# A change to a kernel

A Trainium2 kernel in Tile. Each change is traced through the code before it is run; then its result is given, and at the end why.

## The inputs

From the reference program:

~~~python
D_MODEL = 1024
BATCH = 1
SEQ = 1024
DEPTH = 1
MIX_WIDTH = 2 * D_MODEL
SSD_WIDTH = MIX_WIDTH // 2
SSD_HEAD_DIM = 64
SSD_HEADS = SSD_WIDTH // SSD_HEAD_DIM
SSD_GROUPS = 2
SSD_HEADS_PER_GROUP = SSD_HEADS // SSD_GROUPS
SSD_STATE = 128
SSD_CONV = 4
SSD_CHUNK = 128
SSD_CONV_DIM = SSD_WIDTH + 2 * SSD_GROUPS * SSD_STATE
HGRN_WIDTH = MIX_WIDTH // 4
HGRN_HEAD_DIM = 128
HGRN_HEADS = HGRN_WIDTH // HGRN_HEAD_DIM
HGRN_CHUNK = 64
S5_WIDTH = MIX_WIDTH - SSD_WIDTH - HGRN_WIDTH
S5_GROUP_SIZE = 16
S5_GROUPS = S5_WIDTH // S5_GROUP_SIZE
S5_STATE = 64
S5_MIN_NEG = 1e-4
IN_COLS = SSD_WIDTH + SSD_CONV_DIM + SSD_HEADS + 4 * HGRN_WIDTH + 2 * S5_WIDTH
EPS = 1e-6
kernel_name = "hybrid_ssd_hgrn2_s5_parallel_heads"
_first_inputs = setup_inputs
_narrow_inputs = setup_inputs
~~~

The reference program's inputs, by name, type and shape:

~~~text
x: float32 [1, 1024, 1024]
pre_norm_w: float32 [1, 1024]
post_norm_w: float32 [1, 1024]
w_in: float32 [1, 1024, 5648]
w_out: float32 [1, 2048, 1024]
ssd_conv_w: float32 [1, 4, 1536]
ssd_conv_b: float32 [1, 1536]
ssd_dt_bias: float32 [1, 16]
ssd_a_log: float32 [1, 16]
ssd_d: float32 [1, 16]
ssd_norm_w: float32 [1, 1024]
hgrn_lower_bounds: float32 [1, 512]
hgrn_norm_w: float32 [1, 512]
s5_lambda_re: float32 [1, 32, 64]
s5_lambda_im: float32 [1, 32, 64]
s5_log_step: float32 [1, 32]
s5_b_re: float32 [1, 32, 64, 16]
s5_b_im: float32 [1, 32, 64, 16]
s5_c_re: float32 [1, 32, 16, 64]
s5_c_im: float32 [1, 32, 16, 64]
s5_d: float32 [1, 512]
s5_glu_w: float32 [1, 512, 1024]
s5_glu_b: float32 [1, 1024]
s5_norm_w: float32 [1, 512]
~~~

## The kernel

This version passes the check below. Parts that the changes do not touch are left out, as marked.

~~~python
from contextlib import ExitStack
import concourse.bass as bass
import concourse.tile as tile
from concourse import mybir
from concourse._compat import with_exitstack
F32 = mybir.dt.float32
F32R = mybir.dt.float32r
I32 = mybir.dt.int32
U8 = mybir.dt.uint8
AF = mybir.ActivationFunctionType
ALU = mybir.AluOpType
DRAM = bass.MemoryType.DRAM
PSUM = bass.MemoryType.PSUM
P = 128
D = 1024
L = 1024
KD = D // P
NCH = L // P
EPS = 1e-6
NEG = -3.0e38
Z0, X0, Q0, F0, I0, G0, U0, S0 = 0, 8, 20, 24, 28, 32, 36, 40
HALF = 512
@with_exitstack
def trunk(ctx: ExitStack, tc: tile.TileContext, a: dict, out: bass.AP, dbg=None):
    nc = tc.nc
    V, A, G, T = nc.vector, nc.scalar, nc.gpsimd, nc.tensor
    WQ = nc.scalar
    cst = ctx.enter_context(tc.tile_pool(name="cst", bufs=1))
    sml = ctx.enter_context(tc.tile_pool(name="sml", bufs=2))
    arena = ctx.enter_context(tc.tile_pool(name="arena", bufs=1))
    psum = ctx.enter_context(tc.tile_pool(name="psum", bufs=1, space=PSUM))
    dr = ctx.enter_context(tc.tile_pool(name="dr", bufs=1, space=DRAM))
    pools, home = {}, {}
    def stock(kind, n, cols, dt, pool=arena, tag=None):
        pools.setdefault(kind, [])
        for i in range(n):
            nm = f"{tag or kind}{i}"
            t = pool.tile([P, cols], dt, tag=nm, name=nm)
            home[t.tensor.name] = (kind, t)
            pools[kind].append(t)
# ... lines 41 to 44 left out
    stock("h", NHLF, HALF, F32)
    def get(kind):
        return pools[kind].pop(0)
    def free(*ts_):
        for t in ts_:
            kind, t0 = home[t.tensor.name]
            pools[kind].append(t0)
    phase = ExitStack()
    stock("m", NM, L, F32, phase.enter_context(tc.tile_pool(name="early", bufs=1)))
    banks = {"p": [psum.tile([P, HALF], F32, tag=f"p{i}", name=f"p{i}") for i in range(NPJ)],
             "c": [psum.tile([P, HALF], F32, tag=f"c{i}", name=f"c{i}") for i in range(8 - NPJ)]}
    def ring(kind):
        t = banks[kind].pop(0)
        banks[kind].append(t)
        return t
    def slot():
        return get("m")
    def half():
        return get("h")
    def bank():
        return ring("c")
    def tt(eng, o, x, y, op):
        eng.tensor_tensor(out=o, in0=x, in1=y, op=op)
    def mul(eng, o, x, y):
        eng.tensor_tensor(out=o, in0=x, in1=y, op=ALU.mult)
    def add(eng, o, x, y):
        eng.tensor_tensor(out=o, in0=x, in1=y, op=ALU.add)
    def sub(eng, o, x, y):
        eng.tensor_tensor(out=o, in0=x, in1=y, op=ALU.subtract)
    def ts(eng, o, x, s1, op0, s2=None, op1=None):
        if s2 is None:
            eng.tensor_scalar(out=o, in0=x, scalar1=s1, scalar2=None, op0=op0)
        else:
            eng.tensor_scalar(out=o, in0=x, scalar1=s1, scalar2=s2, op0=op0, op1=op1)
    def stt(o, x, s, y, op0, op1):
        V.scalar_tensor_tensor(out=o, in0=x, scalar=s, in1=y, op0=op0, op1=op1)
    def act(o, x, f, **kw):
        A.activation(out=o, in_=x, func=f, **kw)
    def split(x, hi, lo, eng=None):
        act(hi, x, AF.Copy)
        sub(eng or G, lo, x, hi.bitcast(F32))
    def mm3(o, lh, ll, rh, rl, start, stop):
        T.matmul(o, lh, rh, start=start, stop=False)
        T.matmul(o, lh, rl, start=False, stop=False)
        T.matmul(o, ll, rh, start=False, stop=stop)
    def load_const(name, shape, dt=F32, src=None):
        t = cst.tile(shape, dt, tag=name, name=name)
        nc.sync.dma_start(t, a[name] if src is None else src)
        return t
    def rsqrt(o, v, n, width):
        yt, wt, zt = half(), half(), half()
        y, w, z = yt[:, :n], wt[:, :n], zt[:, :n]
        ts(V, w, v, 1.0 / width, ALU.mult, EPS, ALU.add)
        act(y, w, AF.Abs_reciprocal_sqrt)
        mul(G, z, y, y)
        stt(z, z, -0.5, w, ALU.mult, ALU.mult)
        stt(o, z, 1.5, y, ALU.add, ALU.mult)
        free(yt, wt, zt)
    def c3(x, c=4):
        return x.rearrange("p (c l) -> p c l", c=c)
    def tp3(x):
        return x.rearrange("p (j c) -> p c j", j=8)
    HS = [slice(0, HALF), slice(HALF, L)]
    with tc.high_priority(offset=2 * PRI):
        prew = load_const("pre_w", [P, KD])
    ones = cst.tile([P, P], F32, tag="ones", name="ones")
    V.memset(ones, 1.0)
    warm = cst.tile([P, 1], F32, tag="warm", name="warm")
    A.copy(warm, ones[:, 0:1])
    rsb = cst.tile([P, L], F32, tag="rsb", name="rsb")
    hh, hl, xs = [], [], []
    def begin(ms):
        wr = [get("w") for m in ms]
        for w, m in zip(wr, ms):
            WQ.dma_start(w[:, HS[0]], a["w_in"][m][:, HS[0]])
        for k in range(KD):
            xs.append(slot())
            if k == 0:
                for n in range(2):
                    nc.sync.dma_start(xs[k][:, HS[n]], a["xT"][k][:, HS[n]])
            else:
                nc.sync.dma_start(xs[k], a["xT"][k])
            if k == 3:
# ... lines 128 to 172 left out
    lmask = cst.tile([P, 6, 64], U8, tag="lmask", name="lmask")
    lm = slot()
    nc.sync.dma_start(lm[:, 0:6 * 64], a["lmask"])
    V.tensor_copy(out=lmask.rearrange("p v l -> p (v l)"), in_=lm[:, 0:6 * 64])
    free(lm)
    pmask = load_const("pmask", [P, 2, 64])
    cmask = load_const("cmask", [P, P])
    lbr = load_const("lb", [P, 4])
    def weights(src):
        wr = get("w")
        with tc.high_priority(offset=PRI):
            WQ.dma_start(wr, src)
        out_ = []
        for hf in range(2):
            wh, wl = get("v"), get("v")
            with tc.high_priority(offset=PRI):
                split(wr[:, HS[hf]], wh, wl)
            out_.append((wh, wl))
        free(wr)
        return out_
# ... lines 193 to 205 left out
    def proj_tile(m, kind="m"):
        t = get(kind)
        project(m, lambda ps, n: mul(V, t[:, HS[n]], ps, rsb[:, HS[n]]))
        return t
    def proj_perm(m, kind="x"):
        t = get(kind)
        project(m, lambda ps, n: mul(V, tp3(t)[:, n * 64:(n + 1) * 64, :], ps.rearrange("p (c j) -> p c j", j=8),
                                     rsb[:, HS[n]].rearrange("p (c j) -> p c j", j=8)))
        return t
    def scratch(name, shape):
        return dr.tile(shape, F32, name=name)
# ... lines 217 to 223 left out
    kx_d = [scratch(f"kx{b}", [15 * 16, P]) for b in range(4)]
# ... lines 225 to 227 left out
    ym_d = scratch("ym_d", [NCH, P, D])
    def stage_u(b):
        t = proj_perm(U0 + b)
        nc.sync.dma_start(us_d[b], t.rearrange("p (j c) -> p j c", j=8))
        free(t)
    def stage_g(b):
        t = proj_tile(G0 + b, "x")
        act(t, t, AF.Silu)
        nc.sync.dma_start(gs_d[:, :, b, :].rearrange("c p l -> p c l"), c3(t, NCH))
        free(t)
    def stage_gt(b):
        t = proj_tile(S0 + b, "x")
        act(t, t, AF.Silu)
        nc.sync.dma_start(gt_d[b], t)
        free(t)
    def stage_z(b):
        t = proj_tile(Z0 + b, "x")
        act(t, t, AF.Silu)
        nc.sync.dma_start(zc_d[:, :, b, :].rearrange("c p l -> p c l"), c3(t, NCH))
        free(t)
    cw = load_const("conv_w", [P, 12, 4])
    cb = load_const("conv_b", [P, 12])
    def stage_xbc(i):
        x = proj_tile(X0 + i, "x")
        y = get("x")
        act(y, x, AF.Identity, scale=cw[:, i, 3:4], bias=cb[:, i:i + 1])
        for s in range(1, 4):
            stt(y[:, s:], x[:, :L - s], cw[:, i, 3 - s:4 - s], y[:, s:], ALU.mult, ALU.add)
        act(y, y, AF.Silu)
        nc.sync.dma_start(xc_d[:, :, i, :].rearrange("c p l -> p c l"), c3(y, NCH))
        if dbg is not None:
            nc.sync.dma_start(dbg["xc"][i], y)
        free(x, y)
    lbt = cst.tile([P, 4], F32, tag="lbt", name="lbt")
    lbm = cst.tile([P, 4], F32, tag="lbm", name="lbm")
    sub(V, lbt, lbr, lbr)
    act(lbt, lbt, AF.Exp)
    V.reciprocal(out=lbm, in_=lbt)
    mul(V, lbm, lbt, lbm)
    sub(V, lbt, lbm, lbm)
    ts(V, lbm, lbt, -1.0, ALU.mult, 1.0, ALU.add)
    def value(hd):
        t = proj_tile(I0 + hd)
        v = slot()
        for hf in range(2):
            ps = bank()
            for c in range(4):
                i = hf * 4 + c
                T.transpose(ps[:, c * P:(c + 1) * P], t[:, i * P:(i + 1) * P], ident)
            A.copy(v[:, HS[hf]], ps)
        free(t)
        return c3(v, NCH)
    def hgrn_prep(hd, f, q):
        k = slot()
        act(k, f, AF.Sigmoid, scale=-1.0)
        act(f, f, AF.Sigmoid)
        ts(V, f, f, lbm[:, hd:hd + 1], ALU.mult, lbt[:, hd:hd + 1], ALU.add)
        ts(V, k, k, lbm[:, hd:hd + 1], ALU.mult)
        act(q, q, AF.Silu)
        return f, k, q
    def hgrn_core(hd, f, k, q, v):
        qp, at, tots = slot(), slot(), slot()
        mul(V, qp, q, f)
        def halves(x, h):
            return x.rearrange("p (n t h) -> p n t h", t=2, h=h)
        def product(qq, evac):
            for hf in range(2):
                ps = bank()
                for c in range(4):
                    s = slice((hf * 4 + c) * P, (hf * 4 + c + 1) * P)
                    T.matmul(ps[:, c * P:(c + 1) * P], k[:, s], qq[:, s], start=True, stop=True)
                evac(ps, at[:, HS[hf]])
        def own(t):
            def f(ps, o):
                c2 = [x.rearrange("p (c n t) -> p c n t", c=4, t=2)[:, :, :, t] for x in (o, ps)]
                mul(V, *c2, pmask[:, t:t + 1].to_broadcast([P, 4, 64]))
            return f
        def across(lvl, h):
            def f(ps, o):
                out_ = o.rearrange("p (c n t h) -> p c n t h", c=4, t=2, h=h)[:, :, :, 1, :]
                if h == 2:
                    data = ps.rearrange("p (c n h t) -> p c n h t", c=4, t=2, h=h)[:, :, :, :, 0]
                else:
                    data = ps.rearrange("p (c n t h) -> p c n t h", c=4, t=2, h=h)[:, :, :, 1, :]
                m = lmask[:, lvl].rearrange("p (n h) -> p n h", h=h)
                V.copy_predicated(out=out_, mask=m.unsqueeze(1).to_broadcast([P, 4, 64 // h, h]), data=data)
            return f
        product(q, own(0))
        tot, off, lvl = f, 0, 0
# ... lines 317 to 321 left out
                def both(ps, o):
                    own(1)(ps, o)
                    across(0, 2)(ps, o)
# ... lines 325 to 337 left out
        kt = slot()
# ... lines 339 to 383 left out
    def wout(k, kind, nw, raw="q"):
        wr = get(raw)
        nc.sync.dma_start(wr, a["w_out"][k])
        wh, wl = get(kind), get(kind)
        act(wh, wr, AF.Copy, scale=nw)
        stt(wl, wr, nw, wh.bitcast(F32), ALU.mult, ALU.subtract)
        free(wr)
        return wh, wl
    NG = 8
    sp = {}
    def s5_params():
        tmp_t = slot()
        cols = [tmp_t[:, 32 * i:32 * i + 32] for i in range(32)]
        def c(name):
            if name in ("s5cr", "s5cis", "s5mag8", "s5uc", "s5us"):
                return cst.tile([P, 32], F32, tag=name, name=name)
            return cols.pop(0)
# ... lines 401 to 404 left out
        step, ang, mag = c("s5step"), c("s5ang"), c("s5mag")
# ... lines 406 to 412 left out
        RND = 12582912.0
        ts(V, n, ang, 0.6366197723675814, ALU.mult, RND, ALU.add)
        ts(V, n, n, RND, ALU.subtract)
        stt(r, n, -1.5703125, ang, ALU.mult, ALU.add)
        stt(r, n, -4.8351287841796875e-4, r, ALU.mult, ALU.add)
        stt(r, n, -3.138557740044467e-07, r, ALU.mult, ALU.add)
        mul(V, t0, r, r)
        ts(V, s, t0, 2.718311493989822e-6, ALU.mult, -1.9839334836096632e-4, ALU.add)
        mul(V, s, s, t0)
        stt(s, s, 8.333329385889463e-3, t0, ALU.add, ALU.mult)
        stt(s, s, -1.6666666641626524e-1, t0, ALU.add, ALU.mult)
        stt(s, s, 1.0, r, ALU.add, ALU.mult)
        ts(V, co, t0, 2.439044879627741e-5, ALU.mult, -1.388676377460993e-3, ALU.add)
        mul(V, co, co, t0)
        stt(co, co, 4.16666233237390631894e-2, t0, ALU.add, ALU.mult)
        stt(co, co, -4.99999997251031003120e-1, t0, ALU.add, ALU.mult)
        ts(V, co, co, 1.0, ALU.add)
        ts(V, q, n, 0.25, ALU.mult, RND, ALU.add)
        ts(V, q, q, RND, ALU.subtract)
        stt(q, q, -4.0, n, ALU.mult, ALU.add)
        stt(t0, q, -1.0, q, ALU.mult, ALU.max)
        ts(V, t1, t0, -1.0, ALU.mult, 1.0, ALU.add)
        ts(V, t0, t0, -1.0, ALU.mult, 2.0, ALU.add)
        mul(V, t0, t0, q)
        cosn, sinn = c("s5cos"), c("s5sin")
        mul(V, cosn, t1, co)
        mul(V, n, t0, s)
        sub(V, cosn, cosn, n)
        mul(V, sinn, t0, co)
        mul(V, n, t1, s)
        add(V, sinn, sinn, n)
        pw_re = cst.tile([P, 9, 32], F32, tag="pw_re", name="pw_re")
        pw_im = cst.tile([P, 9, 32], F32, tag="pw_im", name="pw_im")
# ... lines 446 to 453 left out
        V.reciprocal(out=den, in_=den)
        ts(V, t1, pw_re[:, 7], 1.0, ALU.subtract)
        mul(V, cr, t1, lr)
        mul(V, t0, pw_im[:, 7], lim)
# ... lines 458 to 460 left out
        mul(V, t0, t1, lim)
        sub(V, ci, ci, t0)
        mul(V, ci, ci, den)
        cis = c("s5cis")
        ts(V, cis, ci, sg, ALU.mult)
        def cmul(orr, oi, ar, ai, br, bi):
            mul(V, orr, ar, br)
            mul(V, t0, ai, bi)
            sub(V, orr, orr, t0)
            mul(V, oi, ar, bi)
            mul(V, t0, ai, br)
            add(V, oi, oi, t0)
# ... lines 473 to 483 left out
        free(tmp_t)
        sp.update(pr=pw_re, pi=pw_im, cr=cr, cis=cis, mag8=mag8, uc=uc, us=us, sg=sg)
        sp["dm"] = load_const("s5_dm", [P, 16])
        sp["dc"] = load_const("s5_dc", [P, 32])
    def g3(x):
        return x.rearrange("p (g c) -> p g c", g=NG)
    def s5_mats(b):
        gs = slice(b * NG, (b + 1) * NG)
        def gb(x):
            return x[:, gs].unsqueeze(2).to_broadcast([P, NG, 16])
        raw = slot()
        rv = raw[:, 0:512].rearrange("p (i g h) -> p i g h", i=4, g=NG)
        nc.sync.dma_start(rv, a["s5_bc"][:, :, gs, :])
        b1, b2, t0 = [raw[:, i * P:(i + 1) * P].rearrange("p (g h) -> p g h", g=NG) for i in range(4, 7)]
        mul(V, b1, rv[:, 0], gb(sp["cr"]))
        mul(V, t0, rv[:, 1], gb(sp["cis"]))
        sub(V, b1, b1, t0)
        mul(V, b2, rv[:, 1], gb(sp["cr"]))
        mul(V, t0, rv[:, 0], gb(sp["cis"]))
        add(V, b2, b2, t0)
        ts(V, b2, b2, sp["sg"], ALU.mult, -1.0, ALU.mult)
        c1, c2 = rv[:, 2], rv[:, 3]
        ts(V, c1, c1, sp["sg"], ALU.mult)
        ts(V, c2, c2, -1.0, ALU.mult)
        w, v1, ta, tb = slot(), slot(), slot(), slot()
        def g4(x):
            return x.rearrange("p (g i h) -> p g i h", g=NG, i=8)
        def combine(o, x, y, k, op):
            for t, z, pw, eng in ((ta, x, sp["pr"], V), (tb, y, sp["pi"], G)):
                mul(eng, g4(t), z.unsqueeze(2).to_broadcast([P, NG, 8, 16]),
                    pw[:, k:k + 8, gs].rearrange("p i g -> p g i").unsqueeze(3).to_broadcast([P, NG, 8, 16]))
            tt(V, o, ta, tb, op)
        combine(w, b1, b2, 1, ALU.add)
        combine(v1, c1, c2, 0, ALU.add)
        free(ta, tb)
        wg = g3(w)
        kp = bank()
        for g in range(NG):
            T.matmul(kp[:, g * 16:(g + 1) * 16], wg[:, g], c1[:, g], start=True, stop=True)
        kt = sml.tile([P, NG, 16], F32, tag="s5kt", name="s5kt")
        mul(V, kt, sp["dm"].unsqueeze(1).to_broadcast([P, NG, 16]), gb(sp["dc"]))
        add(V, kt, kt, kp[:, 0:P].rearrange("p (g h) -> p g h", g=NG))
        free(raw)
        nc.sync.dma_start(kx_d[b][0:P], kt.rearrange("p g h -> p (g h)"))
        tm = slot()
        kd = kx_d[b]
        nc.sync.dma_start(tm.rearrange("p (r x) -> p r x", r=8),
                          bass.AP(kd.tensor, kd.offset, [[P, P], [16 * P, 8], [1, P]]))
        tq = slot()
        A.copy(tq.rearrange("p (g r h) -> p r g h", r=8, g=NG), tm.rearrange("p (r g h) -> p r g h", r=8, g=NG))
        free(tm)
        e1 = slot()
        for hf in range(2):
            ps = bank()
            for g in range(4):
                T.transpose(ps[:, g * P:(g + 1) * P], wg[:, hf * 4 + g], ident)
            A.copy(e1[:, HS[hf]], ps)
        free(w)
        return tq, v1, e1
    def s5_tables(b):
        ct, st, tmp = slot(), slot(), slot()
        cv, sv = g3(ct), g3(st)
        G.memset(cv[:, :, 0:1], 1.0)
        G.memset(sv[:, :, 0:1], 0.0)
        ph = sml.tile([P, 7, NG], F32, tag="s5ph", name="s5ph")
        pr, pi = ph[:, 5], ph[:, 6]
        for hf in range(2):
            rows = slice(hf * 64, hf * 64 + 64)
            gs = slice((b + hf) * NG, (b + hf + 1) * NG)
            V.tensor_copy(out=pr[rows], in_=sp["uc"][rows, gs])
            V.tensor_copy(out=pi[rows], in_=sp["us"][rows, gs])
        V.tensor_copy(out=cv[:, :, 1:2], in_=pr.unsqueeze(2))
        V.tensor_copy(out=sv[:, :, 1:2], in_=pi.unsqueeze(2))
        n, i = 2, 0
        while n < P:
            nr, ni, sq = ph[:, 2 * i], ph[:, 2 * i + 1], ph[:, 4]
            mul(V, nr, pr, pr)
            mul(V, sq, pi, pi)
            sub(V, nr, nr, sq)
            stt(ni, pr, 2.0, pi, ALU.mult, ALU.mult)
            pr, pi, i = nr, ni, 1 - i
            br = pr.unsqueeze(2).to_broadcast([P, NG, n])
            bi = pi.unsqueeze(2).to_broadcast([P, NG, n])
            tx = tmp[:, 0:NG * n].rearrange("p (g n) -> p g n", g=NG)
            ty = tmp[:, HALF:HALF + NG * n].rearrange("p (g n) -> p g n", g=NG)
            mul(G, tx, sv[:, :, 0:n], bi)
            mul(G, ty, cv[:, :, 0:n], bi)
            mul(V, cv[:, :, n:2 * n], cv[:, :, 0:n], br)
            sub(V, cv[:, :, n:2 * n], cv[:, :, n:2 * n], tx)
            mul(V, sv[:, :, n:2 * n], sv[:, :, 0:n], br)
            add(V, sv[:, :, n:2 * n], sv[:, :, n:2 * n], ty)
            n *= 2
        free(tmp)
        for i, t in enumerate((ct, st)):
            for hf in range(2):
                nc.sync.dma_start(tb_d[b + hf, i], t[hf * 64:hf * 64 + 64])
        free(ct, st)
    def s5_core(b, mats):
        tq, v1, e1 = mats
        RE, IM = slice(0, 64), slice(64, P)
        ct, st = slot(), slot()
        for i, t in enumerate((ct, st)):
            for hf in range(2):
                nc.sync.dma_start(t[hf * 64:hf * 64 + 64], tb_d[b, i])
        gs = slice(b * NG, (b + 1) * NG)
        u = slot()
        uv = g3(u)
        for j in range(8):
            nc.sync.dma_start(
                uv[j * 16:(j + 1) * 16], us_d[b][:, j, :].rearrange("(g h) c -> h g c", h=16))
        r = slot()
        for hf in range(2):
            s = HS[hf]
            p1 = bank()
            for g in range(4):
                i = hf * 4 + g
                T.matmul(p1[:, g * P:(g + 1) * P], g3(e1)[:, i], uv[:, i], start=True, stop=True)
            tx = half()
            mul(V, tx, p1, ct[:, s])
            mul(V, r[RE, s], p1[IM], st[IM, s])
            stt(r[IM, s], p1[RE], -1.0, st[RE, s], ALU.mult, ALU.mult)
            add(G, r[:, s], r[:, s], tx)
            free(tx)
        free(e1)
        rv = g3(r)
        for g in range(NG):
            V.tensor_tensor_scan(out=rv[:, g], data0=sp["mag8"][:, b * NG + g:b * NG + g + 1].to_broadcast([P, P]),
                                 data1=rv[:, g], initial=0.0, op0=ALU.mult, op1=ALU.add)
        pr, pi = slot(), slot()
        for o in (pr, pi):
            G.memset(g3(o)[:, :, 0:1], 0.0)
        before, rest = slice(0, P - 1), slice(1, P)
        mul(G, g3(pi)[IM, :, rest], g3(st)[RE, :, before], rv[RE, :, before])
        mul(V, g3(pr)[:, :, rest], g3(ct)[:, :, before], rv[:, :, before])
        stt(g3(pi)[RE, :, rest], g3(st)[IM, :, before], -1.0, rv[IM, :, before], ALU.mult, ALU.mult)
        add(V, pr, pr, pi)
        free(ct, st, r, pi)
        y = slot()
        for hf in range(2):
            ps = bank()
            for g in range(4):
                i = hf * 4 + g
                o = ps[:, g * P:(g + 1) * P]
                T.matmul(o, g3(tq)[:, i], uv[:, i], start=True, stop=False)
                T.matmul(o, g3(v1)[:, i], g3(pr)[:, i], start=False, stop=True)
            act(y[:, HS[hf]], ps, AF.Gelu_apprx_tanh)
        for j in range(8):
            r0 = (7 - j) * 16
            A.dma_start(
                ys_d[b][:, j, :].rearrange("(g h) c -> h g c", h=16), g3(y)[r0:r0 + 16])
        free(tq, v1, u, pr, y)
    def s5_outputs():
        ys = []
        for b in range(4):
            yh, yl = get("s"), get("s")
            for hf in range(2):
                yt = half()
                nc.sync.dma_start(yt.rearrange("p (j c) -> p j c", j=4), ys_d[b][:, hf * 4:hf * 4 + 4, :])
                split(yt, yh[:, HS[hf]], yl[:, HS[hf]], V)
                free(yt)
            ys.append((yh, yl))
        return ys
    def s5_glu(ys):
        gb = load_const("glu_b", [P, 8])
        tot, rs = [half(), half()], [half(), half()]
        w = []
        for m in range(4):
            wr = get("q")
            nc.sync.dma_start(wr, a["glu_w"][m])
            wh, wl = get("s"), get("s")
            split(wr, wh, wl, V)
            free(wr)
            w.append((c3(wh, 8), c3(wl, 8)))
        for m in range(4):
            o = get("g")
            nc.sync.dma_start(o, gt_d[m])
            ov = o.rearrange("p (c j) -> p j c", j=8)
            wh, wl = w[m]
            for n in range(2):
                pg, pv = bank(), bank()
                for ps, i in ((pg, 1), (pv, 0)):
                    for k in range(4):
                        mm3(ps, wh[:, i * 4 + k], wl[:, i * 4 + k], ys[k][0][:, HS[n]], ys[k][1][:, HS[n]],
                            k == 0, k == 3)
                sg = half()
                act(sg, pg, AF.Sigmoid, bias=gb[:, 4 + m:5 + m])
                stt(sg, pv, gb[:, m:m + 1], sg, ALU.add, ALU.mult)
                on = ov[:, n * 4:n * 4 + 4, :]
                mul(V, on, on, sg.rearrange("p (j c) -> p j c", j=4))
                free(sg)
            for n in range(2):
                if m == 0:
                    act(tot[n], o[:, HS[n]], AF.Square)
                else:
                    sq = half()
                    act(sq, o[:, HS[n]], AF.Square)
                    add(G, tot[n], tot[n], sq)
                    free(sq)
            if dbg is not None:
                nc.sync.dma_start(dbg["s5"][m], o)
            nc.sync.dma_start(sm_d[:, :, m, :].rearrange("c p l -> p c l"), c3(o, NCH))
            free(o)
        for n in range(2):
            ps = bank()
            T.matmul(ps, ones, tot[n], start=True, stop=True)
            rsqrt(rs[n], ps, HALF, 512)
        for x in ys + w:
            free(*x)
        free(*tot)
        return rs
    sd = {}
    def ssd_dt():
        wd = cst.tile([P, KD, 16], F32, tag="wd", name="wd")
        nc.sync.dma_start(wd, a["w_dt"])
        wh = cst.tile([P, KD, 16], F32R, tag="wdh", name="wdh")
        wl = cst.tile([P, KD, 16], F32R, tag="wdl", name="wdl")
        split(wd, wh, wl)
        bias = load_const("dt_bias", [P, 16])
        alog = load_const("a_log", [P, 16])
        aneg = cst.tile([P, 16], F32, tag="aneg", name="aneg")
        act(aneg, alog, AF.Exp)
        ts(V, aneg, aneg, -1.0, ALU.mult)
        raw_t = slot()
        raw = raw_t[:16]
        for n in range(2):
            ps = ring("p")
            s = slice(n * HALF, (n + 1) * HALF)
            for k in range(KD):
                mm3(ps[:16], wh[:, k], wl[:, k], hh[k][:, s], hl[k][:, s], k == 0, k == KD - 1)
            mul(V, raw[:, s], ps[:16], rsb[:16, s])
        pt = bank()
        for c in range(NCH):
            T.transpose(pt[:, c * 16:(c + 1) * 16], raw[:, c * P:(c + 1) * P], ident[:16, :16])
        tmp_t = slot()
        cols = [tmp_t[:, P * i:P * i + P].rearrange("p (c h) -> p c h", h=16) for i in range(8)]
        def c(name):
            if name in ("dtv", "acol"):
                return cst.tile([P, NCH, 16], F32, tag=name, name=name)
            return cols.pop(0)
        x, e, z, z2, s = c("dt"), c("dte"), c("dtz"), c("dtz2"), c("dts")
        add(V, x, pt[:, 0:P].rearrange("p (c h) -> p c h", h=16), bias.unsqueeze(1).to_broadcast([P, NCH, 16]))
        stt(e, x, -1.0, x, ALU.mult, ALU.max)
        act(e, e, AF.Exp, scale=-1.0)
        ts(V, z, e, 2.0, ALU.add)
        V.reciprocal(out=z, in_=z)
        mul(V, z, e, z)
        mul(V, z2, z, z)
        ts(V, s, z2, 1.0 / 17, ALU.mult, 1.0 / 15, ALU.add)
        mul(V, s, s, z2)
        for d in (13, 11, 9, 7, 5, 3):
            stt(s, s, 1.0 / d, z2, ALU.add, ALU.mult)
        stt(s, s, 1.0, z, ALU.add, ALU.mult)
        ts(V, x, x, 0.0, ALU.max)
        dt = c("dtv")
        stt(dt, s, 2.0, x, ALU.mult, ALU.add)
        da = c("dta")
        mul(V, da, dt, aneg.unsqueeze(1).to_broadcast([P, NCH, 16]))
        free(raw_t)
        dat_t, one_t = slot(), slot()
        dat, one = dat_t[:16], one_t[:16]
        G.memset(one, 1.0)
        G.memset(one.rearrange("p (c l) -> p c l", l=P)[:, :, 0:1], 0.0)
        for n in range(2):
            ps = bank()
            for i in range(4):
                T.transpose(ps[:16, i * P:(i + 1) * P], da[:, n * 4 + i], ident)
            A.copy(dat[:, n * HALF:(n + 1) * HALF], ps[:16])
        V.tensor_tensor_scan(out=dat, data0=one, data1=dat, initial=0.0, op0=ALU.mult, op1=ALU.add)
        free(one_t)
        nc.sync.dma_start(ac_d, dat)
        pt = bank()
        for i in range(NCH):
            T.transpose(pt[:, i * 16:(i + 1) * 16], dat[:, i * P:(i + 1) * P], ident[:16, :16])
        ac = c("acol")
        V.tensor_copy(out=ac, in_=pt[:, 0:P].rearrange("p (c h) -> p c h", h=16))
        free(dat_t, tmp_t)
        sd.update(dt=dt, ac=ac)
    def ssd_chunk(c, prev, dsk):
        dt, ac = sd["dt"], sd["ac"]
        xc, bct = slot(), half()
        bc = c3(bct)
        nc.sync.dma_start(xc, xc_d[c, :, 0:8, :].rearrange("p i l -> p (i l)"))
        nc.sync.dma_start(bc, xc_d[c, :, 8:12, :])
        y = slot()
        yv, xv = c3(y, 8), c3(xc, 8)
        last = c == NCH - 1
        new = None if last else slot()
        for g in range(2):
            h0 = g * 8
            rb, seg = slot(), slot()
            rv, sv = c3(rb, 8), c3(seg, 8)
            nc.sync.dma_start(rv, bass.AP(ac_d.tensor, ac_d.offset + h0 * L + c * P, [[0, P], [L, 8], [1, P]]))
            acol = ac[:, c, h0:h0 + 8]
            dtc = dt[:, c, h0:h0 + 8]
            bt, ct = bc[:, g], bc[:, 2 + g]
            gcol = HS[g]
            for h in range(8):
                stt(sv[:, h], rv[:, h], acol[:, h:h + 1], cmask, ALU.subtract, ALU.min)
            act(seg, seg, AF.Exp)
            sps = bank()
            T.matmul(sps[:, 0:P], bt, ct, start=True, stop=True)
            T.transpose(sps[:, P:2 * P], bt, ident)
            mul(V, sv, sv, sps[:, 0:P].unsqueeze(1).to_broadcast([P, 8, P]))
            xp = bank()
            for i in range(4):
                T.transpose(xp[:, i * P:(i + 1) * P], xv[:, g * 4 + i], ident)
            xdt = half()
            xd = c3(xdt, 8)
            mul(V, xd, c3(xp, 8), dtc.unsqueeze(2).to_broadcast([P, 8, 64]))
            if not last:
                btt = sml.tile([P, P], F32, tag="btt", name="btt")
                A.copy(btt, sps[:, P:2 * P])
                de = sml.tile([P, 8], F32, tag="de", name="de")
                sub(V, de.unsqueeze(2), rv[:, :, P - 1:P], acol.unsqueeze(2))
                act(de, de, AF.Exp)
                xet = half()
                mul(G, c3(xet, 8), xd, de.unsqueeze(2).to_broadcast([P, 8, 64]))
                stp = bank()
                T.matmul(stp, btt, xet, start=True, stop=True)
                free(xet)
                if c == 0:
                    A.copy(new[:, gcol], stp)
                else:
                    nv = c3(new[:, gcol], 8)
                    dc = sml.tile([P, 8], F32, tag="dc", name="dc")
                    act(dc.unsqueeze(2), rv[:, :, P - 1:P], AF.Exp)
                    mul(G, nv, c3(prev[:, gcol], 8), dc.unsqueeze(2).to_broadcast([P, 8, 64]))
                    add(V, new[:, gcol], new[:, gcol], stp)
            if c > 0:
                act(rb, rb, AF.Exp)
                mul(G, rv, rv, ct.unsqueeze(1).to_broadcast([P, 8, P]))
            yp = bank()
            for h in range(8):
                o = yp[(h % 2) * 64:(h % 2) * 64 + 64, (h // 2) * P:(h // 2 + 1) * P]
                T.matmul(o, xd[:, h], sv[:, h], start=True, stop=(c == 0))
                if c > 0:
                    T.matmul(o, prev[:, (h0 + h) * 64:(h0 + h + 1) * 64], rv[:, h], start=False, stop=True)
            free(rb, seg, xdt)
            for i in range(4):
                b = g * 4 + i
                stt(yv[:, b], xv[:, b], dsk[:, b:b + 1], yp[:, i * P:(i + 1) * P], ALU.mult, ALU.add)
        free(xc, bct)
        if prev is not None:
            free(prev)
        nc.sync.dma_start(ym_d[c], y)
        free(y)
        return new
    def ssd_gate(c, y):
        nc.sync.dma_start(y, ym_d[c])
        pss = bank()
        sq = half()
        for g in range(2):
            zc = half()
            nc.sync.dma_start(c3(zc), zc_d[c, :, g * 4:g * 4 + 4, :])
            mul(V, y[:, HS[g]], y[:, HS[g]], zc)
            act(zc, y[:, HS[g]], AF.Square)
            add(G, zc[:, 0:2 * P], zc[:, 0:2 * P], zc[:, 2 * P:])
            add(G, sq[:, g * P:(g + 1) * P], zc[:, 0:P], zc[:, P:2 * P])
            free(zc)
        T.matmul(pss[:, 0:2 * P], ones, sq[:, 0:2 * P], start=True, stop=True)
        rst = sq
        rs = c3(rst)
        rsqrt(rst[:, 0:2 * P], pss[:, 0:2 * P], 2 * P, 512)
        yg = y.rearrange("p (g b l) -> p g b l", g=2, b=4)
        mul(V, yg, yg, rs[:, 0:2].unsqueeze(2).to_broadcast([P, 2, 4, P]))
        free(rst)
        if dbg is not None:
            nc.sync.dma_start(dbg["ssd"][c], y)
    def out_prep(c, rs5, kind):
        y, hs = get(kind), get(kind)
        ssd_gate(c, y)
        sm = hs[:, HS[1]]
        nc.sync.dma_start(c3(sm), sm_d[c])
        mul(G, c3(sm), c3(sm), c3(rs5[c // 4])[:, c % 4:c % 4 + 1].to_broadcast([P, 4, P]))
        return y, hs
    def out_gate(c, hs):
        hm, g = hs[:, HS[0]], half()
        nc.sync.dma_start(c3(hm), hm_d[c])
        nc.sync.dma_start(c3(g), gs_d[c])
        mul(G, hm, hm, g)
        free(g)
    def out_final(c, y, hs, w, postw):
        ps = [ring("p"), ring("p")]
        ms = sml.tile([P, 5], F32, tag="ms", name="ms")
        for i, (src, k0) in enumerate(((hs[:, HS[1]], 12), (y[:, HS[0]], 0), (y[:, HS[1]], 4), (hs[:, HS[0]], 8))):
            mh, ml = get("v"), get("v")
            split(src, mh, ml, V)
            for n in range(2):
                for k in range(4):
                    wh, wl = w[k0 + k]
                    mm3(ps[n], c3(mh)[:, k], c3(ml)[:, k], wh[:, HS[n]], wl[:, HS[n]],
                        i == 0 and k == 0, i == 3 and k == 3)
            free(mh, ml)
        free(y, hs)
        xr, o = get("x"), get("x")
        nc.sync.dma_start(xr, a["x"][c * P:(c + 1) * P, :])
        for n in range(2):
            A.copy(o[:, HS[n]], ps[n])
            act(ps[n], ps[n], AF.Square, accum_out=ms[:, 3 + n:4 + n])
        add(V, ms[:, 0:1], ms[:, 3:4], ms[:, 4:5])
        ts(V, ms[:, 0:1], ms[:, 0:1], 1.0 / D, ALU.mult, EPS, ALU.add)
        act(ms[:, 1:2], ms[:, 0:1], AF.Abs_reciprocal_sqrt)
        mul(V, ms[:, 2:3], ms[:, 1:2], ms[:, 1:2])
        stt(ms[:, 2:3], ms[:, 2:3], -0.5, ms[:, 0:1], ALU.mult, ALU.mult)
        stt(ms[:, 3:4], ms[:, 2:3], 1.5, ms[:, 1:2], ALU.add, ALU.mult)
        stt(o, o, ms[:, 3:4], postw, ALU.mult, ALU.mult)
        add(G, o, o, xr)
        nc.sync.dma_start(out[c * P:(c + 1) * P, :], o)
        free(xr, o)
    fill = [(stage_u, i) for i in range(4)] + [(ssd_dt, None)] + [(stage_xbc, i) for i in range(12)]
    fill += [(stage_gt, i) for i in range(4)] + [(stage_z, i) for i in range(8)] + [(stage_g, i) for i in range(4)]
    def filler(n):
        for _ in range(n):
            if fill:
                f, i = fill.pop(0)
                f(*[] if i is None else [i])
    for hd in range(4):
        f, q = first if hd == 0 else (proj_tile(F0 + hd), proj_tile(Q0 + hd))
        v = value(hd)
        hgrn_core(hd, *hgrn_prep(hd, f, q), v)
        if hd == 0:
            s5_params()
            zt = half()
            G.memset(zt[:, 0:P], 0.0)
            for b in range(4):
                nc.sync.dma_start(kx_d[b][P:P + 112], zt[0:112, 0:P])
            free(zt)
        filler(FILL[hd])
    for b in range(4):
        if b % 2 == 0:
            s5_tables(b)
        s5_core(b, s5_mats(b))
        filler(FILL[4 + b])
    filler(len(fill) - 16)
    dsk = load_const("ssd_d", [P, 8])
    mixw = load_const("mix_w", [P, 16])
    prev = None
    for c in range(NCH):
        prev = ssd_chunk(c, prev, dsk)
    filler(4)
    for _ in range(2):
        t = get("x")
        home[t.tensor.name] = ("g", t)
        pools.setdefault("g", []).append(t)
    phase.close()
    late = ctx.enter_context(tc.tile_pool(name="late", bufs=1, reuse_waits="tile"))
    stock("s", 16, L, F32R, late)
    stock("q", NM - 17, L, F32, late)
    postw = late.tile([P, D], F32, tag="postw", name="postw")
    nc.sync.dma_start(postw, a["post_w"].to_broadcast([P, D]))
    rs5 = s5_glu(s5_outputs())
    w = {k: wout(k, "s", mixw[:, k:k + 1]) for k in range(8, 16)}
    filler(8)
    nxt = out_prep(0, rs5, "g")
    filler(4)
    for t in zip(hh, hl):
        free(*t)
    for k in range(8):
        w[k] = wout(k, "r", mixw[:, k:k + 1], "wqw"[k % 3])
    for kind in ("w", "q"):
        for t in pools.pop(kind):
            home[t.tensor.name] = ("x", t)
            pools["x"].append(t)
    pools["g"] = pools["x"]
    out_gate(0, nxt[1])
    for c in range(NCH):
        cur = nxt
        if c < NCH - 1:
            nxt = out_prep(c + 1, rs5, "x")
            out_gate(c + 1, nxt[1])
        out_final(c, *cur, w, postw)
PRI = 3000
FILL = (2, 3, 4, 4, 4, 0, 0, 0)
NM, NX, NW, NR, NV, NHLF, NPJ = 18, 4, 2, 16, 8, 8, 4
def layout(i):
    import numpy as np
    c = np.ascontiguousarray
    f = lambda n: np.asarray(i[n])
    w = f("w_in")[0]
    cols = [(0, 1024), (1024, 2560), (2576, 5648)]
    wk = w.reshape(KD, P, -1)
    w_in = np.concatenate([wk[:, :, lo:hi] for lo, hi in cols], axis=2)
    w_in = w_in.reshape(KD, P, -1, P).transpose(2, 1, 0, 3).reshape(-1, P, KD * P)
    w_dt = wk[:, :, 2560:2576].transpose(1, 0, 2)
    col = lambda v, n: v.reshape(n, P).T
    two = lambda v: np.concatenate([v, v], axis=0)
    bre, bim = f("s5_b_re")[0].transpose(1, 0, 2), f("s5_b_im")[0].transpose(1, 0, 2)
    cre, cim = f("s5_c_re")[0].transpose(2, 0, 1), f("s5_c_im")[0].transpose(2, 0, 1)
    bc = np.stack([np.concatenate([bre, bim]), np.concatenate([bim, bre]),
                   np.concatenate([cre, cim]), np.concatenate([cim, cre])], axis=1)
    glu = f("s5_glu_w")[0].reshape(4, P, 2, 4, P).transpose(3, 1, 2, 0, 4).reshape(4, P, 1024)
    s_, l_ = np.arange(P)[:, None], np.arange(P)[None, :]
    lm = []
    for j in range(1, 7):
        h = 1 << j
        m = (s_ // (2 * h) == l_ // (2 * h)) & (s_ % (2 * h) < h)
        lm.append(m[:, l_[0] % (2 * h) >= h])
    pm = np.stack([s_ == l_[:, 0::2], s_ // 2 == l_[:, 1::2] // 2], axis=1)
    dm = np.zeros((P, 16), np.float32)
    dm[112:, :] = np.eye(16, dtype=np.float32)
    sign = np.concatenate([np.ones((64, 1)), -np.ones((64, 1))]).astype(np.float32)
    d = {
        "x": f("x")[0],
        "xT": f("x")[0].T.reshape(KD, P, L),
        "pre_w": col(f("pre_norm_w")[0], KD),
        "w_in": w_in, "w_dt": w_dt,
        "w_out": f("w_out")[0].reshape(16, P, D),
        "post_w": f("post_norm_w"),
        "conv_w": f("ssd_conv_w")[0].reshape(4, 12, P).transpose(2, 1, 0),
        "conv_b": col(f("ssd_conv_b")[0], 12),
        "dt_bias": np.broadcast_to(f("ssd_dt_bias"), (P, 16)),
        "a_log": np.broadcast_to(f("ssd_a_log"), (P, 16)),
        "ssd_d": col(np.repeat(f("ssd_d")[0], 64), 8),
        "mix_w": col(np.concatenate([f("ssd_norm_w")[0], f("hgrn_norm_w")[0], f("s5_norm_w")[0]]), 16),
        "lb": col(f("hgrn_lower_bounds")[0], 4),
        "lam_re": two(f("s5_lambda_re")[0].T), "lam_im": two(f("s5_lambda_im")[0].T),
        "log_step": np.broadcast_to(f("s5_log_step"), (P, 32)),
        "s5_bc": bc,
        "s5_dc": np.tile(f("s5_d")[0].reshape(32, 16).T, (8, 1)),
        "glu_w": glu, "glu_b": col(f("s5_glu_b")[0], 8),
        "ident": np.eye(P, dtype=np.float32),
        "lmask": np.concatenate(lm, axis=1).astype(np.float32), "pmask": pm.astype(np.float32),
        "cmask": np.where(l_ >= s_, np.float32(0), np.float32(NEG)).astype(np.float32),
        "s5_dm": dm, "ri_sign": sign,
    }
    return {k: c(v) for k, v in d.items()}
def kernel(**inputs):
    import concourse.bacc as bacc
    from concourse.bass_utils import run_bass_kernel_spmd
    arrays = layout(inputs)
    nc = bacc.Bacc("TRN2", target_bir_lowering=False, num_devices=1)
    aps = {k: nc.dram_tensor(f"in_{k}", v.shape, mybir.dt.from_np(v.dtype), kind="ExternalInput").ap()
           for k, v in arrays.items()}
    out = nc.dram_tensor("out_x", (L, D), F32, kind="ExternalOutput").ap()
    with tile.TileContext(nc) as tc:
        trunk(tc, aps, out)
    r = run_bass_kernel_spmd(nc, [{f"in_{k}": v for k, v in arrays.items()}], core_ids=[0])
    return r.results[0]["out_x"].reshape(1, L, D)
~~~

## The check

Each version is built for the chip and then run in the instruction-level simulator with its race detector on. The run must end, and the outputs must be finite and agree with the reference within bounds. A version can fail by a data race, a semaphore race, a deadlock, NaN or inf, wrong values, a read of memory that it has not written, or a refusal by the build. The simulator fills memory that was never written with NaN and refuses most reads of bytes that still belong to an earlier tile. Tile gives a tile its slot at its first write; tiles of one tag take their slots in the order in which the code first writes them, while other ready work may be reordered; a deadlock over slots is found when the kernel is built. The race detector takes semaphore waits and drains, with what follows from them, as order. Queue order serves between TensorE's matmuls and transposes, except in the row-tile case below; on another engine it does not order a compute instruction's write after an earlier compute instruction's read, whatever the distance. It also counts as data races, when nothing orders them, two engines on one PSUM bank and 32-partition quadrant, reads included; two matmuls from different row tiles of one tiling mode into one bank and quadrant; and two Pool instructions in which different Q7 cores both read or both write the same 16 partitions, the cores being counted from each operand's start partition. A wait on an engine's compute instruction covers its earlier compute instructions. Most reads of SBUF or PSUM bytes last written under another tensor's name are refused, padding included.

## Change 1, to the kernel above

~~~diff
--- before.py
+++ after.py
@@ -17,7 +17,6 @@
 KD = D // P
 NCH = L // P
 EPS = 1e-6
-NEG = -3.0e38
 Z0, X0, Q0, F0, I0, G0, U0, S0 = 0, 8, 20, 24, 28, 32, 36, 40
 HALF = 512
 @with_exitstack
@@ -520,11 +519,13 @@
         kp = bank()
         for g in range(NG):
             T.matmul(kp[:, g * 16:(g + 1) * 16], wg[:, g], c1[:, g], start=True, stop=True)
-        kt = sml.tile([P, NG, 16], F32, tag="s5kt", name="s5kt")
+        kth = half()
+        kt = kth[:, 0:P].rearrange("p (g h) -> p g h", g=NG)
         mul(V, kt, sp["dm"].unsqueeze(1).to_broadcast([P, NG, 16]), gb(sp["dc"]))
         add(V, kt, kt, kp[:, 0:P].rearrange("p (g h) -> p g h", g=NG))
         free(raw)
-        nc.sync.dma_start(kx_d[b][0:P], kt.rearrange("p g h -> p (g h)"))
+        nc.sync.dma_start(kx_d[b][0:P], kth[:, 0:P])
+        free(kth)
         tm = slot()
         kd = kx_d[b]
         nc.sync.dma_start(tm.rearrange("p (r x) -> p r x", r=8),
@@ -778,12 +779,14 @@
             bt, ct = bc[:, g], bc[:, 2 + g]
             gcol = HS[g]
             for h in range(8):
-                stt(sv[:, h], rv[:, h], acol[:, h:h + 1], cmask, ALU.subtract, ALU.min)
-            act(seg, seg, AF.Exp)
+                act(sv[:, h], rv[:, h], AF.Relu, scale=-1.0, bias=acol[:, h:h + 1])
+            act(seg, seg, AF.Exp, scale=-1.0)
             sps = bank()
             T.matmul(sps[:, 0:P], bt, ct, start=True, stop=True)
             T.transpose(sps[:, P:2 * P], bt, ident)
-            mul(V, sv, sv, sps[:, 0:P].unsqueeze(1).to_broadcast([P, 8, P]))
+            sc = sml.tile([P, P], F32, tag="sc", name="sc")
+            mul(V, sc, sps[:, 0:P], cmask)
+            mul(V, sv, sv, sc.unsqueeze(1).to_broadcast([P, 8, P]))
             xp = bank()
             for i in range(4):
                 T.transpose(xp[:, i * P:(i + 1) * P], xv[:, g * 4 + i], ident)
@@ -810,18 +813,25 @@
                     mul(G, nv, c3(prev[:, gcol], 8), dc.unsqueeze(2).to_broadcast([P, 8, 64]))
                     add(V, new[:, gcol], new[:, gcol], stp)
             if c > 0:
-                act(rb, rb, AF.Exp)
-                mul(G, rv, rv, ct.unsqueeze(1).to_broadcast([P, 8, P]))
+                off, e = bank(), half()
+                for i in range(4):
+                    T.matmul(off[:, i * P:(i + 1) * P], prev[:, (h0 + 2 * i) * 64:(h0 + 2 * i + 2) * 64], ct,
+                             start=True, stop=True)
+                for t in range(2):
+                    rows = slice(t * 64, t * 64 + 64)
+                    act(c3(e)[rows], rb.rearrange("p (i t l) -> p i t l", i=4, t=2)[rows, :, t, :], AF.Exp)
+                mul(V, e, off, e)
             yp = bank()
             for h in range(8):
                 o = yp[(h % 2) * 64:(h % 2) * 64 + 64, (h // 2) * P:(h // 2 + 1) * P]
-                T.matmul(o, xd[:, h], sv[:, h], start=True, stop=(c == 0))
-                if c > 0:
-                    T.matmul(o, prev[:, (h0 + h) * 64:(h0 + h + 1) * 64], rv[:, h], start=False, stop=True)
+                T.matmul(o, xd[:, h], sv[:, h], start=True, stop=True)
             free(rb, seg, xdt)
             for i in range(4):
                 b = g * 4 + i
                 stt(yv[:, b], xv[:, b], dsk[:, b:b + 1], yp[:, i * P:(i + 1) * P], ALU.mult, ALU.add)
+            if c > 0:
+                add(G, y[:, gcol], y[:, gcol], e)
+                free(e)
         free(xc, bct)
         if prev is not None:
             free(prev)
@@ -890,17 +900,11 @@
         add(G, o, o, xr)
         nc.sync.dma_start(out[c * P:(c + 1) * P, :], o)
         free(xr, o)
-    fill = [(stage_u, i) for i in range(4)] + [(ssd_dt, None)] + [(stage_xbc, i) for i in range(12)]
-    fill += [(stage_gt, i) for i in range(4)] + [(stage_z, i) for i in range(8)] + [(stage_g, i) for i in range(4)]
-    def filler(n):
-        for _ in range(n):
-            if fill:
-                f, i = fill.pop(0)
-                f(*[] if i is None else [i])
-    for hd in range(4):
+    dsk = load_const("ssd_d", [P, 8])
+    mixw = load_const("mix_w", [P, 16])
+    def head(hd):
         f, q = first if hd == 0 else (proj_tile(F0 + hd), proj_tile(Q0 + hd))
-        v = value(hd)
-        hgrn_core(hd, *hgrn_prep(hd, f, q), v)
+        hgrn_core(hd, *hgrn_prep(hd, f, q), value(hd))
         if hd == 0:
             s5_params()
             zt = half()
@@ -908,19 +912,20 @@
             for b in range(4):
                 nc.sync.dma_start(kx_d[b][P:P + 112], zt[0:112, 0:P])
             free(zt)
-        filler(FILL[hd])
-    for b in range(4):
+    def batch(b):
         if b % 2 == 0:
             s5_tables(b)
         s5_core(b, s5_mats(b))
-        filler(FILL[4 + b])
-    filler(len(fill) - 16)
-    dsk = load_const("ssd_d", [P, 8])
-    mixw = load_const("mix_w", [P, 16])
-    prev = None
-    for c in range(NCH):
-        prev = ssd_chunk(c, prev, dsk)
-    filler(4)
+    def chunk(c):
+        sd["prev"] = ssd_chunk(c, sd.get("prev"), dsk)
+    steps = {"h": head, "s": batch, "c": chunk, "u": stage_u, "x": stage_xbc, "a": stage_gt, "z": stage_z,
+             "g": stage_g, "d": lambda i: ssd_dt()}
+    done = dict.fromkeys(steps, 0)
+    def emit(plan):
+        for step in plan.replace(" ", ""):
+            steps[step](done[step])
+            done[step] += 1
+    emit(PLAN)
     for _ in range(2):
         t = get("x")
         home[t.tensor.name] = ("g", t)
@@ -933,9 +938,9 @@
     nc.sync.dma_start(postw, a["post_w"].to_broadcast([P, D]))
     rs5 = s5_glu(s5_outputs())
     w = {k: wout(k, "s", mixw[:, k:k + 1]) for k in range(8, 16)}
-    filler(8)
+    emit("z" * (8 - done["z"]))
     nxt = out_prep(0, rs5, "g")
-    filler(4)
+    emit("g" * (4 - done["g"]))
     for t in zip(hh, hl):
         free(*t)
     for k in range(8):
@@ -953,7 +958,7 @@
             out_gate(c + 1, nxt[1])
         out_final(c, *cur, w, postw)
 PRI = 3000
-FILL = (2, 3, 4, 4, 4, 0, 0, 0)
+PLAN = "huu huud hxxxx hxxxx sxxxx sss cccccccc aaaa"
 NM, NX, NW, NR, NV, NHLF, NPJ = 18, 4, 2, 16, 8, 8, 4
 def layout(i):
     import numpy as np
@@ -1003,7 +1008,7 @@
         "glu_w": glu, "glu_b": col(f("s5_glu_b")[0], 8),
         "ident": np.eye(P, dtype=np.float32),
         "lmask": np.concatenate(lm, axis=1).astype(np.float32), "pmask": pm.astype(np.float32),
-        "cmask": np.where(l_ >= s_, np.float32(0), np.float32(NEG)).astype(np.float32),
+        "cmask": (l_ >= s_).astype(np.float32),
         "s5_dm": dm, "ri_sign": sign,
     }
     return {k: c(v) for k, v in d.items()}
~~~

### Trace

1. Hunks in order.
 - `NEG` is removed; its printed use was in `layout`.
 - `s5_mats`: `kt` becomes a view of a half `kth[:, 0:P]`, and sml tag `s5kt` goes.
 - `ssd_chunk`, mask: `stt(... subtract, min)` on V becomes eight `Relu` activations on A, then `Exp` with scale -1. New sml tag `sc` holds masked scores.
 - `ssd_chunk`, state term: four matmuls into new bank `off`, exponentials into half `e`, and a V product. The accumulating matmuls into `yp` go, and a Pool add into `y` comes.
 - Driver: `fill`/`filler`/`FILL` become `emit(PLAN)`, `dsk` and `mixw` load earlier, and `value(hd)` is evaluated after `hgrn_prep`.
 - `layout`: `cmask` becomes 1/0.

2. `kth`. Does the DMA see the right bytes? `kt = kth[:, 0:P].rearrange("p (g h) -> p g h", g=NG)` gives [128, 8, 16], 128 contiguous columns. The `mul` writes all of them, the `add` rewrites all, and the DMA sends `kth[:, 0:P]`, [128, 128], into `kx_d[b][0:P]`. Nothing outside the 128 columns is read. `free(kth)` only returns the standing tile to a Python list; the next user touches the same tile, so its write is tracked against the DMA's read. Rows 128 to 239 of `kx_d` come from `head(0)`'s zero DMAs, and the reader reaches row 127 + 16*7 = 239, exactly 240 rows.

3. Stock of halves. In `s5_mats` one is held. In `ssd_chunk`: `bct`, `xdt`, then `xet` taken and freed, then `e`. The peak is 3 of 8, so `pop(0)` never meets an empty list. `e` is freed inside the group under the same `c > 0` that took it.

4. Sml space: `s5kt` was 8*16*4 = 512 bytes times 2; `sc` is 128*4 = 512 bytes times 2. The growth is zero.

5. Relu form. For head h the activation gives relu(-rv + acol), with `bias=acol[:, h:h + 1]` a [P, 1] fp32 operand. Old value: min(rv - acol, cmask), then exp. For l >= s, the cumulative sum at l is at most that at s if every step is non-positive. `aneg` is -exp(...) and `dt` is 2*s + max(x, 0) >= 0, so `da` <= 0. The scan multiplies by 0 at each chunk start, so sums are per chunk and non-increasing. Hence acol - rv >= 0, relu is the identity, and exp(-relu) equals exp(rv - acol). For l < s relu would be of a non-positive number, giving 0 and exp 1, to be masked. No overflow arises, since every exponent is at most 0. The Trainium skill's ScalarE page gives func(scale*in + bias) as one fused operation, so the sign order is right.

6. Does the mask land on the right triangle? `sps[:, 0:P]` is bt.T @ ct: partition s, column l. `cmask` is `(l_ >= s_)` with s_ down rows, so [s, l] = 1 for l >= s. `sc` is written whole by `mul(V, sc, sps[:, 0:P], cmask)` and then broadcast over 8 heads as [P, 8, P]. One PSUM input; the output is SBUF. The second `mul` now has both inputs in SBUF from partition 0. A finite 1 times 0 is 0. The dtype in `layout` is float32, matching `load_const("cmask", [P, P])`. No printed line outside `ssd_chunk` reads `cmask`; the left-out lines are not judged.

7. `off` matmul, c=1, g=0, i=0: lhsT = `prev[:, 0:128]`, heads 0 and 1, [n, 128]; rhs = `ct` [n, 128]. Output is [128, 128]: rows 0-63 head 0, rows 64-127 head 1. g=1, i=3: (8+6)*64 = 896 to 1024, heads 14 and 15, inside the 1024 columns. `prev` had both halves written for g=0 and g=1 of the earlier chunk: at c=0 by `A.copy(new[:, gcol], stp)`, later by `mul` and `add`. At c=7 `prev` exists and `new` is None; the `off` block does not use `new`.

8. Exponentials. `rb.rearrange("p (i t l) -> p i t l", i=4, t=2)[rows, :, t, :]` is [64, 4, 128], head 2i+t at row half t. `rb` is broadcast over partitions by the step-0 DMA, so rows 64-127 carry the same values. The output `c3(e)[rows]` is [64, 4, 128]. The two trips fill all 128 rows and 512 columns before `mul(V, e, off, e)`. The old code scaled C by exp(rb) before contracting; the factor depends only on l, so scaling afterwards is equal. `rb` is no longer overwritten, and its `rv[:, :, P - 1:P]` reads for `de` and `dc` still take raw sums.

9. Layout of the sum. `yp` places head h at rows (h%2)*64, columns (h//2)*128, the same as `off`. `stt` writes `yv[:, g*4+i]`, columns g*512 + i*128, and `add(G, y[:, gcol], y[:, gcol], e)` matches. All Pool operands are SBUF from partition 0, so no Q7 core touches another's partitions. The add reads what V wrote; that cross-engine dependency, and the later DMA of `y`, are tracked on one tile.

10. PSUM ring of four. With c in 1..6 a group takes sps, xp, stp, off, yp = banks 0, 1, 2, 3, 0. Is bank 0 still needed when `yp` writes it? Its readers, `mul(V, sc...)` and `A.copy(btt...)`, are both written earlier, so the overwrite waits on them. In the next group: 1, 2, 3, 0, 1; `off` takes bank 0 after the `stt` reads of `yp`. At c=7: 0, 1, 2, 3 in shape, since there is no stp. V and A both read `sps`, in one bank; same-bank pairs on two engines are serialized within a tensor.

11. Bits in `yp`. Every matmul now starts and ends its own group. The Trainium skill's PSUM page says a first_mm clears bits, not data, over bank and quadrants, so h=2 clearing h=0's bits leaves h=0's results. Nothing accumulates later. K is 128 throughout, so there are no distinct row tiles. The same holds for `off`.

12. Plan by hand: "huu" u0,u1; "huud" u2,u3,dt; two "hxxxx" x0-7; "sxxxx" x8-11; "sss"; eight c; four a. The old list had 33 entries, FILL took 2+3+4+4+4 = 17, and `len(fill) - 16` was 0, then 4 of `stage_gt`. The orders are identical. Later `"z" * 8` and `"g" * 4` match `filler(8)` and `filler(4)`. `us_d[0]` to `[3]` are written before the first s, `xc_d` before the first c.

13. Names: `sd.get("prev")` is None at c=0, then the returned tile, each freed once. `head` closes over `first`, assigned in left-out lines and not rebound inside `head`. `PLAN` is a module name read at call time. `dsk` and `mixw` have own cst tags, written by their DMA before use.

14. Evaluation order: now `hgrn_prep` takes `k`, then `value` takes t and v: f, q, k, t, v = 5 slots. `hgrn_core` itself reaches f, k, q, v, qp, at, tots on its printed lines, which is more, so no new peak forms. `value` does not read f or q. `hgrn_core` is partly left out; its argument order `f, k, q, v` is kept.

15. Weighing. No fault was followed to a failure. The riskiest new access is `yp` reusing the bank of `sps` in the same group; it is closed by the earlier-written reads in `mul(V, sc, ...)` and `A.copy(btt, ...)`. The next riskiest is the relu identity, closed by `dt` >= 0 and `aneg` < 0. The forecast is a pass.

Verdict before the run: it passes the check (chance of passing: 90 in 100).

### Result

The version passed the check.

## Why change 1 passed

A near version produced NaN or inf:

~~~text
NonfiniteError: dt.float32@m16_126_set:[[1024, 128], [1, 128]]_acted has 7750 nonfinite elements, 47.30224609375%
~~~

From that version to this one:

~~~diff
--- before.py
+++ after.py
@@ -719,5 +719,5 @@
         cols = [tmp_t[:, P * i:P * i + P].rearrange("p (c h) -> p c h", h=16) for i in range(8)]
         def c(name):
-            if name in ("dtv", "nac"):
+            if name in ("dtv", "acol"):
                 return cst.tile([P, NCH, 16], F32, tag=name, name=name)
             return cols.pop(0)
@@ -756,10 +756,10 @@
         for i in range(NCH):
             T.transpose(pt[:, i * 16:(i + 1) * 16], dat[:, i * P:(i + 1) * P], ident[:16, :16])
-        nac = c("nac")
-        ts(V, nac, pt[:, 0:P].rearrange("p (c h) -> p c h", h=16), -1.0, ALU.mult)
+        ac = c("acol")
+        V.tensor_copy(out=ac, in_=pt[:, 0:P].rearrange("p (c h) -> p c h", h=16))
         free(dat_t, tmp_t)
-        sd.update(dt=dt, nac=nac)
+        sd.update(dt=dt, ac=ac)
     def ssd_chunk(c, prev, dsk):
-        dt, nac = sd["dt"], sd["nac"]
+        dt, ac = sd["dt"], sd["ac"]
         xc, bct = slot(), half()
         bc = c3(bct)
@@ -775,10 +775,11 @@
             rv, sv = c3(rb, 8), c3(seg, 8)
             nc.sync.dma_start(rv, bass.AP(ac_d.tensor, ac_d.offset + h0 * L + c * P, [[0, P], [L, 8], [1, P]]))
-            nacol = nac[:, c, h0:h0 + 8]
+            acol = ac[:, c, h0:h0 + 8]
             dtc = dt[:, c, h0:h0 + 8]
             bt, ct = bc[:, g], bc[:, 2 + g]
             gcol = HS[g]
             for h in range(8):
-                act(sv[:, h], rv[:, h], AF.Exp, bias=nacol[:, h:h + 1])
+                act(sv[:, h], rv[:, h], AF.Relu, scale=-1.0, bias=acol[:, h:h + 1])
+            act(seg, seg, AF.Exp, scale=-1.0)
             sps = bank()
             T.matmul(sps[:, 0:P], bt, ct, start=True, stop=True)
@@ -786,5 +787,5 @@
             sc = sml.tile([P, P], F32, tag="sc", name="sc")
             mul(V, sc, sps[:, 0:P], cmask)
-            stt(sv, sv, 1.0, sc.unsqueeze(1).to_broadcast([P, 8, P]), ALU.min, ALU.mult)
+            mul(V, sv, sv, sc.unsqueeze(1).to_broadcast([P, 8, P]))
             xp = bank()
             for i in range(4):
@@ -797,5 +798,5 @@
                 A.copy(btt, sps[:, P:2 * P])
                 de = sml.tile([P, 8], F32, tag="de", name="de")
-                add(V, de.unsqueeze(2), rv[:, :, P - 1:P], nacol.unsqueeze(2))
+                sub(V, de.unsqueeze(2), rv[:, :, P - 1:P], acol.unsqueeze(2))
                 act(de, de, AF.Exp)
                 xet = half()
~~~

The most fragile place is the decay for l < s, where `rv - acol` is positive and grows with distance. The rule comes from the message: a non-finite activation result is refused at once, even if a later instruction would clamp it.

The near version ran `act(sv[:, h], rv[:, h], AF.Exp, bias=nacol[:, h:h + 1])` on the raw difference and clamped afterwards with `ALU.min`. One head's [128, 128] block has 16384 elements, 8128 of them strictly below the mask's diagonal. The message counts 7750, or 47.302%, in an activation output with row stride 1024 and 128 columns, which fits one `sv[:, h]`. The shortfall of 378 equals 127 + 126 + 125, so likely only the three nearest subdiagonals stayed finite. The message does not name the line.

The passing version forms `AF.Relu` with `scale=-1.0` first. For l < s it gives 0, so `act(seg, seg, AF.Exp, scale=-1.0)` gives 1. For l >= s, `aneg` below zero and `dt` at or above zero make the sums non-increasing, so Relu changes nothing. The 1/0 `cmask` then multiplies only finite values. The former kernel was protected by `ALU.min` with `cmask` before its `Exp`.

The trace in hindsight. The forecast was right. Step 5 decided it: it shows that every exponent is at most 0 and that the unwanted triangle becomes exp 1 before masking. Step 6 completes it with the orientation of the mask and a finite 1 times 0. Step 15 ranks reuse of the `sps` bank above the Relu identity, while the near run shows that overflow was the place that actually broke. Step 14 rests partly on left-out lines of `hgrn_core`, where frees of `f` or `q` cannot be seen. The pass settles, for the simulator, the doubts over slots, the bank ring and the emission order. Nothing on a chip was run.

To carry over. When a causal mask moves from before an exponential to after it, check that the exponent is bounded in the masked triangle too, since the checker refuses an infinite activation result even where a later min would remove it.
